# A change to a kernel

A Trainium2 kernel in Tile. Each change is traced through the code before it is run; then its result is given, and at the end why.

## The inputs

From the reference program:

~~~python
D_MODEL = 1024
BATCH = 1
SEQ = 1024
DEPTH = 1
DEC_BATCH = 8
DEC_SEQ = 1
PAST_LEN = 8192
PAGE_SIZE = 128
H_A = 8
HD_A = 64
D_A = H_A * HD_A
A_PATTERNS = ((128, 1), (512, 4), (2048, 16))
W_A = 2048
A_BLOCK = 128
H_B = 8
KV_B = 2
HD_B = 64
D_B = H_B * HD_B
W_B = 128
H_C = 4
HD_C = 128
D_C = H_C * HD_C
N_MEM = 256
NUM_BUCKETS = 32
MAX_DISTANCE = 2048
EPS = 1e-6
IN_SIZES = (D_A, D_A, D_A, D_A,
            D_B, KV_B * HD_B, KV_B * HD_B, D_B,
            D_C, D_C,
            D_MODEL, D_MODEL, D_MODEL)
IN_WIDTH = sum(IN_SIZES)
kernel_name = "hybrid_dilated_swa_memory_decoder_step"
_drawn_inputs = setup_inputs
def setup_inputs(seed: int = 0) -> dict:
    key = jax.random.key(seed)
    ks = jax.random.split(key, 32)
    f32 = jnp.float32
    def nrm(k, shape, scale=1.0):
        return jax.random.normal(k, shape, f32) * scale
    wa_buf = min(W_A, PAST_LEN)
    wb_buf = min(W_B, PAST_LEN)
    return {
        "x_prompt": nrm(ks[0], (BATCH, SEQ, D_MODEL)),
        "x_sample": nrm(ks[1], (DEC_BATCH, DEC_SEQ, D_MODEL)),
        "mem_prompt": nrm(ks[2], (BATCH, N_MEM, D_MODEL)),
        "cache_a_k": nrm(ks[3], (DEPTH, DEC_BATCH, wa_buf, H_A, HD_A)),
        "cache_a_v": nrm(ks[4], (DEPTH, DEC_BATCH, wa_buf, H_A, HD_A)),
        "cache_b_k": nrm(ks[5], (DEPTH, DEC_BATCH, wb_buf, KV_B, HD_B)),
        "cache_b_v": nrm(ks[6], (DEPTH, DEC_BATCH, wb_buf, KV_B, HD_B)),
        "cache_mem_k": nrm(ks[7], (DEPTH, DEC_BATCH, N_MEM, H_C, HD_C)),
        "cache_mem_v": nrm(ks[8], (DEPTH, DEC_BATCH, N_MEM, H_C, HD_C)),
        "rel_bias": nrm(ks[9], (NUM_BUCKETS, H_A + H_B), 0.5),
        "ln_g": 1.0 + nrm(ks[10], (DEPTH, D_MODEL), 0.05),
        "w_in": nrm(ks[11], (DEPTH, D_MODEL, IN_WIDTH), D_MODEL ** -0.5),
        "gq_a": 1.0 + nrm(ks[12], (DEPTH, HD_A), 0.05),
        "gk_a": 1.0 + nrm(ks[13], (DEPTH, HD_A), 0.05),
        "gq_b": 1.0 + nrm(ks[14], (DEPTH, HD_B), 0.05),
        "gk_b": 1.0 + nrm(ks[15], (DEPTH, HD_B), 0.05),
        "gq_c": 1.0 + nrm(ks[16], (DEPTH, HD_C), 0.05),
        "gk_c": 1.0 + nrm(ks[17], (DEPTH, HD_C), 0.05),
        "sinks_b": nrm(ks[18], (DEPTH, H_B), 0.5),
        "mem_ln_g": 1.0 + nrm(ks[19], (DEPTH, D_MODEL), 0.05),
        "w_mem_kv": nrm(ks[20], (DEPTH, D_MODEL, 2 * D_C), D_MODEL ** -0.5),
        "w_br_a": nrm(ks[21], (DEPTH, D_A, D_MODEL), D_A ** -0.5),
        "w_br_b": nrm(ks[22], (DEPTH, D_B, D_MODEL), D_B ** -0.5),
        "w_br_c": nrm(ks[23], (DEPTH, D_C, D_MODEL), D_C ** -0.5),
        "w_out": nrm(ks[24], (DEPTH, D_MODEL, D_MODEL), D_MODEL ** -0.5),
    }
def setup_inputs(seed=0):
    import zlib
    import numpy as np
    out = dict(_drawn_inputs(seed))
    spreads = {}
    factors = {'gq_a': 8.0, 'gq_b': 8.0, 'gq_c': 8.0, 'sinks_b': 64.0}
    for name, (base, spread) in spreads.items():
        noise = np.random.default_rng([zlib.crc32(name.encode()), seed]).standard_normal(out[name].shape)
        drawn = base * np.exp(spread * noise) if base else spread * noise
        out[name] = jnp.asarray(drawn.astype(out[name].dtype))
    for name, factor in factors.items():
        out[name] = (out[name] * factor).astype(out[name].dtype)
    return out
~~~

## The kernel

This version passes the check below. Parts that the changes do not touch are left out, as marked.

~~~python
import math
from collections import deque
import numpy as np
import concourse.bass as bass
import concourse.tile as tile
from concourse import mybir
from concourse.masks import make_identity
F32 = mybir.dt.float32
F32R = mybir.dt.float32r
AF = mybir.ActivationFunctionType
ALU = mybir.AluOpType
AX = mybir.AxisListType
PSUM = bass.MemoryType.PSUM
DRAM = bass.MemoryType.DRAM
P = 128
NS = 8
NP = 1024
NT = NP + NS
CH = NT // 3
NEG = -1.0e30
EPS = 1e-6
SC_C = 128 ** -0.5
PARTS = ((0, 0), (0, 1), (1, 0))
AHEAD_FIRST, AHEAD = 3, 3
SPLIT_FIRST, SPLIT = 3, 2
AHEAD_LAST, SPLIT_LAST = 4, 3
BUSY, BUSY_SAMPLES = 3000.0, 3500.0
# ... lines 28 to 34 stand in the diff
REP_AT = (0, 384, 897)
TAB_B, TAB_A = 768, 1281
ORDER = np.arange(NP).reshape(8, 32, 4).transpose(0, 2, 1).reshape(-1)
PLACE = np.argsort(ORDER)
def ap(t, off, dims):
    return bass.AP(tensor=t.tensor, offset=t.offset + off, ap=dims)
def free(a):
    n = 1
    for _, c in a.ap[1:]:
        n *= c
    return n
def _nat(x):
    return x[:, :NP].rearrange("p (k r i) -> p k r i", r=4, i=32)
def _res(x):
    return x[:, :NP].rearrange("p (r k i) -> p k r i", r=4, i=32)
class Pace:
    def __init__(self):
        self.t = dict(tensor=0.0, scalar=0.0, vector=0.0, gpsimd=0.0, sync=0.0, hw=0.0, dma=0.0)
# ... lines 53 to 55 left out
        self.held = dict(vector=deque(maxlen=6), gpsimd=deque(maxlen=6))
# ... lines 57 to 133 left out
class Kern:
# ... lines 135 to 140 left out
        self.waiting = []
# ... lines 142 to 145 left out
        self.rb = {}
        self.begun = False
        self.start = True
        self.wide = deque([("D", 2), ("O", 2), ("Sc", 1), ("D", 2), ("O", 2), ("M", 1)])
    def name(self, s):
        self.n += 1
        return f"{s}_{self.n}"
    def slab(self, dt=F32, nm="s"):
        return self.slabs.tile([P, NT], dt, name=self.name(nm), tag="S", bufs=SLABS)
    def small(self, shape, tag, bufs, dt=F32):
        return self.smalls.tile(shape, dt, name=self.name(tag), tag=tag, bufs=bufs)
    def ps(self, tag, bufs):
        t = self.psums.tile([P, 512], F32, name=self.name("ps" + tag), tag=tag, bufs=bufs)
        self.banks.setdefault(tag, deque([None] * bufs)).append(t.tensor.name)
        self.banks[tag].popleft()
        return t
    def bank(self, tag="T", n=1):
# ... lines 163 to 169 stand in the diff
    def psT(self):
        return self.ps("T", 2)
    def dram(self, shape, dt=F32, nm="d"):
        return self.drams.tile(shape, dt, name=self.name(nm))
    def ok(self, *tiles):
        now = self.pace.t["tensor"]
        return all(self.pace.ready.get(t.tensor.name, 0.0) <= now for t in tiles)
    def when(self, tiles, f, *a, banks=0, soon=False):
        self.waiting.append((self.tick_no, tiles, f, a, banks, soon))
    def after(self, flag, f, *a):
        if flag in self.flags:
            f(*a)
        else:
            self.when([], self.after, flag, f, *a, soon=True)
    def idle(self, busy=BUSY):
        t = self.pace.t
        return self.duos is None or not self.begun or max(t["vector"], t["scalar"]) <= t["tensor"] + busy
    def tick(self):
# ... lines 188 to 196 left out
        todo, self.waiting = self.waiting, []
        for w in todo:
            t, tiles, f, a, banks, soon = w
            if t < self.tick_no and (soon or self.idle()) and self.ok(*tiles) and self.bank("T", banks):
# ... lines 201 to 212 left out
    def round(self, out, in_):
        t = self.pace.t
        if t["gpsimd"] <= t["scalar"]:
            self.nc.gpsimd.tensor_scalar(out, in_, 1.0, 0.0, op0=ALU.mult, op1=ALU.add)
        else:
            self.nc.scalar.activation(out, in_, AF.Copy)
    def rest(self, out, in_, lead, bias=0.0):
        t = self.pace.t
        pool = self.wi > 5 and t["gpsimd"] + 1.1 * free(in_) + bias < t["vector"]
# ... lines 222 to 256 left out
    def wnext(self):
        i = self.wi
        if self.wr == i < self.wh and self.ok(self.wsp[i][0]):
            self.wahead(0, 0, i + 1)
        if self.wh == i < self.wd and self.ok(self.wraw[i]):
            self.wahead(0, i + 1, 0)
    def wpump(self):
        self.wahead(self.wi + self.wdepth, 0, 0)
        if self.wr < self.wh and (self.start and self.wr <= self.wi or self.ok(self.wsp[self.wr][0])):
            self.wahead(0, 0, self.wr + 1)
        if self.wh < min(self.wi + self.wsoon, self.wd) and self.ok(self.wraw[self.wh]):
# ... lines 268 to 271 left out
    def fm(self, ps, w, rhs, nk, c0, c1, halves=True):
        n = 3 * nk
        for j, (x, y, k) in enumerate(self.order(nk)):
            self.nc.tensor.matmul(ps[:, :c1 - c0], w[x][:, k * P:(k + 1) * P], rhs[k][y][:, c0:c1], start=j == 0, stop=j == n - 1)
            if halves and j == n // 2 - 1:
                yield
    def setup(self):
# ... lines 279 to 289 left out
        for _ in range(WARM):
# ... lines 291 to 299 left out
        nc.vector.tensor_scalar(self.gq[:, 0:1], self.vec[:, 16:17], 0.125, None, op0=ALU.mult)
        nc.vector.tensor_scalar(self.gq[:, 1:2], self.vec[:, 18:19], 0.125, None, op0=ALU.mult)
        self.nsink = self.small([P, 8], "nsink", 1)
        nc.vector.tensor_scalar(self.nsink, self.vec[:, 24:32], -1.0, None, op0=ALU.mult)
# ... lines 304 to 313 left out
    def bias_tables(self):
        nc = self.nc
        self.tab = self.dram([8, OH_COLS], nm="tab")
        self.rep = [self.dram([8, 32, 384], nm="rep") for _ in REP_AT]
# ... lines 318 to 348 left out
    def mem_split(self, j):
        nc = self.nc
        h, l = self.slab(F32R, "mh"), self.slab(F32R, "ml")
        for k in range(4):
# ... lines 353 to 356 left out
            nc.vector.scalar_tensor_tensor(l[:, s], r, g, h[:, s].bitcast(F32), op0=ALU.mult, op1=ALU.subtract)
            self.mhl.append((h[:, s], l[:, s]))
    def w_first(self):
# ... lines 360 to 366 left out
        def split(half):
            s = slice(half * 512, half * 512 + 512)
            self.nc.gpsimd.tensor_scalar(hi[:, s], raw[:, s], 1.0, 0.0, op0=ALU.mult, op1=ALU.add)
            self.nc.vector.tensor_sub(lo[:, s], raw[:, s], hi[:, s].bitcast(F32))
        return load, split
    def mem_squares(self):
        nc = self.nc
        sq = [self.slab(F32, "ms") for _ in range(2)]
# ... lines 375 to 382 left out
    def rstd(self, acc, c0, n, m, scratch, flag):
# ... lines 384 to 389 left out
        nc.scalar.activation(r[:m, :n], p[:m, :n], AF.Sqrt, bias=self.eps[:m], scale=1.0 / 1024)
        nc.vector.reciprocal(r[:m, :n], r[:m, :n])
        d = acc[:, scratch:scratch + n * m]
        nc.vector.tensor_tensor(d[:m].rearrange("p (j t) -> p j t", j=n), self.ident[:m, None, :m].to_broadcast([m, n, m]),
                                r[:m, :n, None].to_broadcast([m, n, m]), op=ALU.mult)
        self.when([acc], self.rstd_row, d, n, m, r, flag, soon=True)
    def rstd_row(self, d, n, m, r, flag):
# ... lines 397 to 399 left out
        self.flags.add(flag)
    def mem_phase(self):
# ... lines 402 to 420 left out
        def sums(sh, sl):
# ... lines 422 to 427 left out
            rs = self.small([P, CH], "st", 1)
            nc.scalar.activation(rs[:4, :256], pk[:4, :256], AF.Sqrt, bias=self.eps[:4], scale=1.0 / 128)
# ... lines 430 to 435 left out
        def bc(sc):
            rbk = self.slab(F32, "rbk")
            nc.sync.dma_start(out=rbk[:, :1024], in_=ap(sc, 0, [[0, P], [1, 1024]]))
            self.when([rbk], fin, rbk, soon=True)
        def fin(rbk):
            nc.vector.scalar_tensor_tensor(kraw[:, :1024], kraw[:, :1024], self.vec[:, 21:22], rbk[:, :1024], op0=ALU.mult, op1=ALU.mult)
            nc.sync.dma_start(out=io["o_mk"], in_=kraw[:, :1024])
            self.mkh, self.mkl = self.slab(F32R, "mkh"), self.slab(F32R, "mkl")
            nc.scalar.activation(self.mkh[:, :1024], kraw[:, :1024], AF.Copy)
            nc.vector.tensor_sub(self.mkl[:, :1024], kraw[:, :1024], self.mkh[:, :1024].bitcast(F32))
            self.flags.add("mk")
        self.need("mrb")
        row, rb = self.rb.pop("mrb")
        nc.vector.tensor_tensor(k3, k3, row[:, None, :256].to_broadcast([P, 4, 256]), op=ALU.mult)
# ... lines 450 to 453 left out
        ds = [self.ps("O", 2) for _ in range(2)]
# ... lines 455 to 470 left out
    def x_part(self, c, i):
        t = self.slab(F32, "x")
        n = min(3, 8 - 3 * i)
        self.nc.sync.dma_start(out=t[:, :n * CH].rearrange("p (k t) -> p k t", k=n),
                               in_=ap(self.io["xT"], 3 * i * P * NT + c * CH, [[NT, P], [P * NT, n], [1, CH]]))
# ... lines 476 to 479 left out
    def x_squares(self, c, x, q=()):
        q = list(q)
        for i in range(len(q), 3):
            n = CH * min(3, 8 - 3 * i)
# ... lines 484 to 493 left out
    def x_sum(self, c, x, q):
# ... lines 495 to 497 left out
        nc.vector.tensor_add(a[:, :2 * CH], a[:, :2 * CH], q[2][:, :2 * CH])
        nc.vector.tensor_add(a[:, :CH], a[:, :CH], a[:, CH:2 * CH])
        nc.vector.tensor_add(a[:, :CH], a[:, :CH], a[:, 2 * CH:])
        self.when([a], self.rstd, a, 0, 4, 86, CH, ("xrb", c), soon=True)
# ... lines 502 to 506 left out
    def x_norm(self, c, x, k0):
        nc = self.nc
        if ("xrb", c) not in self.flags or k0 == 0 and not self.ok(self.rb["xrb", c][0]):
            self.when([], self.x_norm, c, x, k0, soon=True)
            return
        rb = self.rb["xrb", c][0][:, :CH]
        if not self.h:
            self.h = [(self.slab(F32R, "hh"), self.slab(F32R, "hl")) for _ in range(8)]
        s = slice(c * CH, (c + 1) * CH)
        k1 = k0 + NORM[c]
        ts = [(k, x[k // 3][:, k % 3 * CH:(k % 3 + 1) * CH]) for k in range(k0, k1)]
        for i in range(len(ts) + 1):
            if i < len(ts):
                k, t = ts[i]
                nc.vector.scalar_tensor_tensor(t, t, self.vec[:, k:k + 1], rb, op0=ALU.mult, op1=ALU.mult)
# ... lines 522 to 529 left out
        self.flags.add(("h", c))
        if c == 2:
            self.when([self.oh[0]], self.bias_tables, soon=True)
    def normed(self, gains, hd, done, chunk_major=False):
# ... lines 534 to 539 left out
        def sums(ti, c, sh, sl, ss):
            for x, t in enumerate((sh, sl)):
                o = (126 if per == 2 else 254) - (32 * c + per * ti)
                nc.tensor.matmul(ss[:, :CH], self.sel[:, o:o + P], t,
# ... lines 544 to 546 left out
        def stats(ss):
            rs = self.small([P, CH], "st", 1)
            n = 64 + nr
            nc.scalar.activation(rs[:n], ss[:n, :CH], AF.Sqrt, bias=self.eps[:n], scale=1.0 / hd)
            nc.vector.reciprocal(rs[:n], rs[:n])
            self.flags.add(("stats", self.groups))
            self.when([rs], rows, rs, soon=True)
        def rows(rs):
            sc = self.dram([nr, NT])
            for c in range(3):
                nc.sync.dma_start(out=sc[:, c * CH:(c + 1) * CH], in_=rs[32 * c:32 * c + nr])
            self.when([sc], bc, sc, 0, soon=True)
        def bc(sc, ti):
            rb = self.slab(F32, "rb")
            self.spread(rb, sc, per * ti * NT, NT, per)
            self.when([rb], fin, rb, sc, ti)
        def fin(rb, sc, ti):
            if ti + 1 < nt:
                self.when([], bc, sc, ti + 1, soon=True)
            nc.vector.scalar_tensor_tensor(raws[ti], raws[ti], gains[ti], rb, op0=ALU.mult, op1=ALU.mult)
            done(ti, raws[ti])
        def unit(ti, c, w):
# ... lines 569 to 571 left out
            yield from self.fm(d, w, self.h, 8, c * CH, (c + 1) * CH)
            s = slice(c * CH, (c + 1) * CH)
            t = self.slab(F32R, "sq")
            sh, sl = t[:, :CH], t[:, CH:2 * CH]
            t = None
            sq = self.small([P, CH], "c1", 2)
            nc.scalar.activation(sh, d[:, :CH], AF.Square)
            nc.scalar.activation(raw[:, s], d[:, :CH], AF.Copy)
            nc.gpsimd.tensor_mul(sq, raw[:, s], raw[:, s])
            nc.gpsimd.tensor_sub(sl, sq, sh.bitcast(F32))
            if ss is None:
# ... lines 583 to 590 left out
            for c in range(3):
                self.need(("h", c))
                for ti in range(nt):
                    if c == 0:
                        ws.append(self.wget())
                        raws.append(self.slab(F32, "raw"))
                    yield from unit(ti, c, ws[ti])
        else:
            for ti in range(nt):
                w = self.wget()
                raws.append(self.slab(F32, "raw"))
                for c in range(3):
                    yield from unit(ti, c, w)
    def z_tile(self, mixer, t):
        nc = self.nc
        w = self.wget()
        sz = self.slab(F32, "sz")
        for c in range(3):
            d = self.ps("D", 2)
            yield from self.fm(d, w, self.h, 8, c * CH, (c + 1) * CH)
            tz = self.small([P, CH], "c1", 2)
            nc.scalar.activation(tz, d[:, :CH], AF.Tanh, scale=0.5)
            nc.vector.scalar_tensor_tensor(sz[:, c * CH:(c + 1) * CH], tz, 1.0, d[:, :CH], op0=ALU.add, op1=ALU.mult)
            yield
        nc.gpsimd.tensor_copy(self.zs[:, mixer * 4 + t, :], sz[:, NP:NT])
        nc.sync.dma_start(out=self.zsc[mixer, t], in_=sz[:, :NP])
    def va_phase(self):
        nc, io = self.nc, self.io
        self.vsc = self.dram([8, P, NP], nm="vhl")
        self.vsr = self.dram([8, NP, P], nm="vhl")
        def turn(t, v, g, hs):
            if not hs:
                hs = [self.slab(F32R, "vhl") for _ in range(2)]
            p = self.psT()
            for j in range(4):
                nc.tensor.transpose(p[:, j * P:(j + 1) * P], v[:, (4 * g + j) * P:(4 * g + j + 1) * P], self.ident)
            for hh in range(2):
                x = hs[hh][:, g * 512:(g + 1) * 512].rearrange("p (b x d) -> p b x d", b=4, x=2)
                pv = p.rearrange("p (b k d) -> p b k d", b=4, k=2)[:, :, hh]
                nc.scalar.activation(x[:, :, 0], pv, AF.Copy)
                nc.vector.tensor_sub(x[:, :, 1], pv, x[:, :, 0].bitcast(F32))
            if g == 0:
                self.when([], turn, t, v, 1, hs, banks=1)
                return
            for hh in range(2):
                h, x = 2 * t + hh, hs[hh][:, :NP].bitcast(F32)
                nc.sync.dma_start(out=self.vsc[h], in_=x)
                for r in range(4):
                    nc.sync.dma_start(out=ap(self.vsr, (h * NP + r) * P, [[4 * P, 32], [P * P, 8], [1, P]]),
                                      in_=x[32 * r:32 * r + 32].rearrange("p (b c) -> p b c", b=8))
            self.flags.add(("va", t))
        for t in range(4):
            w = self.wget()
            v = self.slab(F32, "va")
            for c in range(3):
                d = self.ps("D", 2)
                yield from self.fm(d, w, self.h, 8, c * CH, (c + 1) * CH)
                nc.scalar.activation(v[:, c * CH:(c + 1) * CH], d[:, :CH], AF.Copy)
                yield
            nc.sync.dma_start(out=io["o_va"][t], in_=v)
# ... lines 651 to 657 stand in the diff
            except StopIteration:
                self.duos = None
# ... lines 660 to 693 stand in the diff
        a = slice(hh * 64, hh * 64 + 64)
        b = slice(64 - hh * 64, 128 - hh * 64)
        nc.scalar.activation(t[a, :NP], q[a, :NP], AF.Copy)
        nc.vector.tensor_sub(t[b, :NP], q[a, :NP], t[a, :NP].bitcast(F32))
        return t
    def split_k(self, k, hh):
        nc = self.nc
        kh, kl = self.slab(F32R, "kh"), self.slab(F32R, "kl")
        a = slice(hh * 64, hh * 64 + 64)
        b = slice(64 - hh * 64, 128 - hh * 64)
        nc.scalar.activation(kh[a, :NP], k[a, :NP], AF.Copy)
        nc.vector.tensor_sub(kl[a, :NP], k[a, :NP], kh[a, :NP].bitcast(F32))
        nc.sync.dma_start(out=kh[b, :NP].bitcast(F32), in_=kh[a, :NP].bitcast(F32))
        nc.sync.dma_start(out=kl[b, :NP].bitcast(F32), in_=kl[a, :NP].bitcast(F32))
        return kh, kl
    def stream(self):
        todo = deque(self.heads_c() + self.heads_b() + self.heads_a())
        cur = None
        while todo or cur:
            if cur is None:
# ... lines 714 to 721 left out
            for i, d in enumerate(cur.duos()):
                yield d
                if nxt is None and i >= cur.lead and todo and todo[0].ready():
                    nxt = todo.popleft()
                    nxt.prep()
            cur.done()
            cur = nxt
    def heads_c(self):
        K, nc = self, self.nc
        class Head:
            lead = 1
            def __init__(self, h):
                self.h = h
            def ready(self):
                return ("qc", self.h) in K.flags and "mk" in K.flags
            def prep(self):
                q = K.qc.pop(self.h)
                self.q = K.slab(F32R, "qh"), K.slab(F32R, "ql")
                nc.scalar.activation(self.q[0][:, :NP], q[:, :NP], AF.Copy)
                nc.vector.tensor_sub(self.q[1][:, :NP], q[:, :NP], self.q[0][:, :NP].bitcast(F32))
            def duos(self):
                st = K.small([P, 2, 8], "stc", 2)
                o = K.slab(F32, "oc")
                for d in range(4):
                    yield DuoC(K, self.h, d, self.q, st, o)
            def done(self):
                self.q = None
        return [Head(h) for h in range(4)]
    def chain_c(self, h, st, o):
        nc = self.nc
        w = self.small([P, 8], "wc", 2)
        nc.vector.reciprocal(w, st[:, 1])
        nc.vector.tensor_scalar(w, w, 0.25, None, op0=ALU.mult)
        self.when([w], self.row_chain, w, 8, 2, h, [o], 1, banks=1)
    def row_chain(self, w, n, mixer, t, os, rows):
        nc = self.nc
        p = self.psT()
        nc.tensor.transpose(p[:n, :P], w, self.ident)
        r = self.small([32, P], "wr", 1)
        nc.scalar.activation(r[:n], p[:n, :P], AF.Copy)
        sc = self.dram([n, P])
        nc.sync.dma_start(out=sc, in_=r[:n])
# ... lines 764 to 785 left out
    def row_out(self, mixer, t, o):
        self.nc.sync.dma_start(out=self.ysc[mixer, t], in_=o[:, :NP])
        self.flags.add(("y", mixer, t))
    def heads_b(self):
        K = self
        class Head:
# ... lines 792 to 796 left out
            def prep(self):
                t, hh = divmod(self.h, 2)
                if self.h == 0:
                    K.kbs = [K.split_k(K.kb, 0)]
                    K.vb_turn()
                if self.h == 3:
                    K.kbs.append(K.split_k(K.kb, 1))
                    K.kb = None
                self.q2 = K.split_q(K.qb[t], hh)
                if hh:
                    K.qb[t] = None
                if self.h % 4 == 0:
                    K.bias_b, b = K.slab(F32, "bias"), K.slab(F32, "bn")
                    K.bias_tiles(b[:, :NP], 2, self.h, 4)
                    K.bias_turn(K.bias_b[:, :NP], b[:, :NP])
                self.bias = K.bias_b[:, 256 * (self.h % 4):256 * (self.h % 4) + 256]
                if self.h == 7:
                    K.bias_b = None
            def duos(self):
                t, hh = divmod(self.h, 2)
                if hh == 0:
                    K.stb, K.ob = K.small([P, 8, 2, 2], "stb", 2), K.slab(F32, "ob")
                for d in range(4):
                    yield DuoN(K, self.q2, K.kbs[t // 2], self.bias, d, K.stb[:, 2 * d:2 * d + 2, hh], hh, K.vbs[t // 2], K.ob, K.nsink[:, self.h:self.h + 1],
                               (lambda t=t, st=K.stb, o=K.ob: K.when([st], K.chain_b, t, st, o)) if hh == 1 and d == 3 else None)
            def done(self):
                self.q2 = self.bias = None
                if self.h == 3:
                    K.kbs[0] = None
                if self.h == 7:
                    K.kbs = K.vbs = None
        return [Head(h) for h in range(8)]
    def chain_b(self, t, st, o):
        nc = self.nc
        e = self.small([P, 2, 8], "eb", 2)
        for hh in range(2):
            h = 2 * t + hh
            nc.scalar.activation(e[:, hh], st[:, :, hh, 0], AF.Exp, bias=self.vec[:, 24 + h:25 + h], scale=1.0)
        w = self.small([P, 2, 8], "wb", 2)
        for hh in range(2):
            nc.vector.tensor_add(e[:, hh], e[:, hh], st[:, :, hh, 1])
        nc.vector.reciprocal(w, e)
        nc.vector.tensor_scalar(w, w, 0.25, None, op0=ALU.mult)
        self.when([w], self.row_chain, w.rearrange("p h b -> p (h b)"), 16, 1, t, [o], 2, banks=1)
    def heads_a(self):
        K = self
        class Head:
# ... lines 844 to 847 left out
                return ("qa", self.h // 2) in K.flags and ("va", self.h // 2) in K.flags
            def prep(self):
                t, hh = divmod(self.h, 2)
                self.q2 = K.split_q(K.qa[t], hh)
                self.k2 = K.split_k(K.ka[t], hh)
                if hh:
                    K.qa[t] = K.ka[t] = None
                self.v = [K.v_load(self.h, 0)]
                if hh == 0:
                    K.bias_a, b = K.slab(F32, "bias"), K.slab(F32, "bn")
                    K.bias_tiles(b[:, :512], 0, self.h, 2)
                    K.bias_tiles(K.bias_a[:, 512:1024], 1, self.h, 2)
                    K.bias_turn(K.bias_a[:, :512], b[:, :512])
                self.bias = [K.bias_a[:, 256 * j:256 * j + 256] for j in (hh, 2 + hh)]
                if self.h == 7:
                    K.bias_a = None
            def duos(self):
                t, hh = divmod(self.h, 2)
                if hh == 0:
                    K.flags.add(("abegin", t))
                    K.sta = [K.small([P, 4, 2, 2, 2], "sta", 4) for _ in range(2)]
                    K.oa = [K.slab(F32, "oa") for _ in range(2)]
                for d in range(4):
                    yield DuoN(K, self.q2, self.k2, self.bias[0], d, K.sta[0][:, 2 * (d % 2):2 * (d % 2) + 2, d // 2, hh], hh, self.v[0],
                               K.oa[0], 3.0e38, None)
                    if d == 0:
                        self.v.append(K.v_load(self.h, 1))
                        self.qr = K.slab(F32R, "qr")
                        K.nc.gpsimd.tensor_copy(_res(self.qr), _nat(self.q2))
                for d in range(4):
                    yield DuoR(K, self.qr, self.k2, self.bias[1], d, K.sta[1][:, d, :, hh], hh, self.v[1], K.oa[1], 3.0e38,
                               (lambda t=t, st=K.sta, o=K.oa: K.when(st, K.chain_a, t, st, o)) if hh == 1 and d == 3 else None)
            def done(self):
                self.q2 = self.qr = self.k2 = self.v = self.bias = None
        return [Head(h) for h in range(8)]
    def v_load(self, h, s):
        nc = self.nc
        v = self.slab(F32R, "v")
        vf = v[:, :NP].bitcast(F32)
        if s == 0:
            nc.sync.dma_start(out=vf, in_=self.vsc[h])
# ... lines 889 to 893 left out
    def chain_a(self, t, st, o):
        nc = self.nc
        sc = self.dram([P, 32])
        nc.sync.dma_start(out=sc, in_=st[0].rearrange("p j b h q -> p (j b h q)"))
        self.when([sc], self.chain_a2, t, st, o, sc, soon=True)
    def chain_a2(self, t, st, o, sc):
# ... lines 900 to 904 left out
        self.when([rn], self.chain_a3, t, st, o, rn)
    def chain_a3(self, t, st, o, rn):
        nc = self.nc
        rr = st[1].rearrange("p r b h q -> p (r b h) q")
# ... lines 909 to 921 left out
        for s in range(2):
            for hh in range(2):
                nc.vector.scalar_tensor_tensor(w[:, s, hh], e[:, s].rearrange("p (r b h) -> p r b h", r=4, b=2)[:, :, :, hh], 0.25,
                                               m4[:, :, :, hh], op0=ALU.mult, op1=ALU.mult)
        self.when([w], self.row_chain, w.rearrange("p s h r b -> p (s h r b)"), 32, 0, t, o, 2, banks=1)
    def sample(self, mixer, t, nh, q, k, v, ksrc, vsrc, tabcol, sink):
# ... lines 928 to 931 left out
        n = nk + 1 if k is not None else nk
# ... lines 933 to 936 left out
        late = self.duos is None
# ... lines 938 to 947 left out
        if k is not None:
# ... lines 949 to 956 left out
        L = row[:2 * NS, :385] if late else self.small([2 * NS, 385], "sL", 1)
        if tabcol is not None:
            nc.sync.dma_start(out=L[:, :n], in_=ap(self.tab, 2 * t * OH_COLS + tabcol, [[0, NS], [OH_COLS, 2], [1, n]]))
# ... lines 960 to 964 left out
        for i in range(npat):
# ... lines 966 to 969 left out
            nc.vector.tensor_reduce(lg[:, i], kt[:, :NP].rearrange("p (x d) -> p x d", x=nx), AX.X, ALU.add)
# ... lines 971 to 976 left out
        yield lg, L
# ... lines 978 to 982 left out
        if k is not None:
            nc.tensor.matmul(pt[:nx, nk:n], qk.rearrange("p b h -> p (b h)"), self.ones[:, 0:1], start=True, stop=True,
                             skip_group_check=True)
        sc = 1.0 if tabcol is not None else SC_C
        st = self.small([2 * NS, 4], "sst", 2)[:nx]
        if tabcol is not None:
            nc.vector.tensor_tensor(L[:nx, :n], pt[:nx, :n], L[:nx, :n], op=ALU.add)
        else:
            nc.vector.tensor_copy(L[:nx, :n], pt[:nx, :n])
        nc.vector.tensor_reduce(st[:, 0:1], L[:nx, :n], AX.X, ALU.max)
        if sink is not None:
            nc.vector.tensor_tensor(st[:, 0:1], st[:, 0:1], sink, op=ALU.max)
        nc.vector.tensor_scalar(st[:, 1:2], st[:, 0:1], -sc, None, op0=ALU.mult)
        yield st, L
        nc.scalar.activation(L[:nx, :n], L[:nx, :n], AF.Exp, bias=st[:, 1:2], scale=sc, accum_out=st[:, 2:3])
        if sink is not None:
            nc.scalar.activation(st[:, 3:4], sink, AF.Exp, bias=st[:, 1:2], scale=1.0)
        yield st, L
        if sink is not None:
            nc.vector.tensor_add(st[:, 2:3], st[:, 2:3], st[:, 3:4])
        nc.vector.reciprocal(st[:, 2:3], st[:, 2:3])
        nc.vector.tensor_scalar(L[:nx, :n], L[:nx, :n], st[:, 2:3], 0.25, op0=ALU.mult, op1=ALU.mult)
        yield L,
        dp = [self.dram([nh, NS, P]) for _ in range(npat)]
        for i in range(npat):
            nc.sync.dma_start(out=ap(dp[i], 0, [[P, NS], [NS * P, nh], [1, P]]), in_=L[:nx, i * P:(i + 1) * P])
        ds = dp[0]
        if k is not None:
            ds = self.dram([2, NS])
            nc.sync.dma_start(out=ap(ds, 0, [[1, NS], [NS, 2], [1, 1]]), in_=L[:nx, nk:n])
        yield tuple(dp) + (ds,)
        og = self.small([P, 4, NS], "sog", 2)
        if k is not None:
# ... lines 1016 to 1022 left out
        for i in range(npat):
# ... lines 1024 to 1027 left out
            nc.vector.tensor_reduce(og[:, i], vt[:, :NP].rearrange("p (b k) -> p b k", b=NS), AX.X, ALU.add)
# ... lines 1029 to 1034 left out
        if k is not None:
# ... lines 1036 to 1038 left out
        self.flags.add(("ys", mixer, t))
# ... lines 1040 to 1064 left out
    def vb_tile(self):
# ... lines 1066 to 1068 left out
        for c in range(3):
            d = self.ps("D", 2)
            yield from self.fm(d, w, self.h, 8, c * CH, (c + 1) * CH)
            nc.scalar.activation(v[:, c * CH:(c + 1) * CH], d[:, :CH], AF.Copy)
# ... lines 1073 to 1076 left out
        self.flags.add("vb")
    def vb_turn(self):
        nc = self.nc
        self.vbs = [self.slab(F32R, "vb") for _ in range(2)]
        for g in range(2):
# ... lines 1082 to 1084 left out
            for kv in range(2):
                v = self.vbs[kv][:, g * 512:(g + 1) * 512].rearrange("p (b x d) -> p b x d", b=4, x=2)
                pv = p.rearrange("p (b k d) -> p b k d", b=4, k=2)[:, :, kv]
                nc.scalar.activation(v[:, :, 0], pv, AF.Copy)
                nc.vector.tensor_sub(v[:, :, 1], pv, v[:, :, 0].bitcast(F32))
        self.vb = None
    def y_fetch(self, mixer):
# ... lines 1092 to 1104 left out
        def split(t, r):
# ... lines 1106 to 1109 left out
            if None not in y:
                self.flags.add(("yhl", mixer))
# ... lines 1112 to 1115 left out
    def gate(self, x, mt):
# ... lines 1117 to 1119 left out
        for c in range(3):
            d = self.dense()
            yield from self.fm(d, w, self.h, 8, c * CH, (c + 1) * CH)
            nc.scalar.activation(sg[:, c * CH:(c + 1) * CH], d[:, :CH], AF.Tanh, scale=0.5)
# ... lines 1124 to 1129 left out
    def m_split(self, mt, c):
        nc = self.nc
        s = slice(c * CH, (c + 1) * CH)
# ... lines 1133 to 1139 left out
    def branch(self, x, last):
# ... lines 1141 to 1146 left out
        for mt in range(8):
# ... lines 1148 to 1152 left out
            for c in range(3):
                d = self.dense()
                yield from self.fm(d, w, y, 4, c * CH, (c + 1) * CH, halves=False)
                s = slice(c * CH, (c + 1) * CH)
                nc.vector.scalar_tensor_tensor(sg[:, s], sg[:, s], 1.0, d[:, :CH], op0=ALU.add, op1=ALU.mult)
                if x < 2:
                    nc.gpsimd.tensor_add(m[:, s], m[:, s], sg[:, s])
                if last and mt > 5:
                    for _ in range(3):
# ... lines 1162 to 1164 left out
    def out_phase(self):
# ... lines 1166 to 1171 left out
        for mt in range(8):
            w = self.wget()
            xr, nxt = nxt, load(mt + 1) if mt < 7 else None
            for c in range(3):
                s = slice(c * CH, (c + 1) * CH)
# ... lines 1177 to 1179 left out
                yield from self.fm(d, w, self.mhl, 8, c * CH, (c + 1) * CH)
                nc.vector.tensor_tensor(xr[:, s], d[:, :CH], xr[:, s], op=ALU.add)
# ... lines 1182 to 1205 left out
    def main(self):
# ... lines 1207 to 1228 left out
        def done_c(i, t):
            nc.gpsimd.tensor_copy(self.qs[:, 8 + i], t[:, NP:NT])
            self.qc[i] = t
            self.flags.add(("qc", i))
        def done_b(i, t):
            if i == 0:
# ... lines 1235 to 1237 left out
                self.flags.add("kb")
            else:
                nc.gpsimd.tensor_copy(self.qs[:, 4 + i - 1], t[:, NP:NT])
                self.qb[i - 1] = t
                self.flags.add(("qb", i - 1))
        def qk_a(t):
            def done_a(i, x):
# ... lines 1245 to 1247 left out
                else:
# ... lines 1249 to 1251 left out
                    self.flags.add(("qa", t))
# ... lines 1253 to 1265 left out
        def plan():
            while (jobs or fill) and len(self.W) - self.wi < 2:
                if jobs and (jobs[0][1] is None or jobs[0][1] in self.flags):
                    j = jobs.popleft()
                elif fill:
                    j = fill.popleft()
                elif todo:
# ... lines 1273 to 1283 left out
        for _ in self.normed([vec[:, 20:21]] * 4, 128, done_c, True):
# ... lines 1285 to 1288 left out
        while todo:
            if len(fill) < 4 and not self.ys_:
                self.y_fetch(2)
            for _ in todo.popleft()():
# ... lines 1293 to 1300 left out
        for x in (2, 1, 0):
            yield from self.branch(x, x == 0)
        yield from self.out_phase()
    def run(self):
        tc = self.tc
        with tc.tile_pool(name="slabs", bufs=1) as self.slabs, tc.tile_pool(name="smalls", bufs=1) as self.smalls, \
                tc.tile_pool(name="psums", bufs=1, space=PSUM) as self.psums, \
                tc.tile_pool(name="drams", bufs=1, space=DRAM) as self.drams, tc.manual_schedule():
            self.qc, self.qb, self.qa, self.ka, self.sz = {}, {}, {}, {}, {}
            self.ysc = {(x, t): self.dram([P, NP], nm="y") for x in range(3) for t in range(4)}
            self.gsc = {(x, t): self.dram([P, NT], nm="g") for x in range(3) for t in range(8)}
            self.zsc = {(x, t): self.dram([P, NP], nm="z") for x in range(3) for t in range(4)}
            self.weights()
            self.setup()
            self.qs = self.small([P, 12, NS], "qs", 1)
            self.ks_a = self.small([P, 4, NS], "ksa", 1)
            self.vs_a = self.small([P, 4, NS], "vsa", 1)
            self.ks_b = self.small([P, NS], "ksb", 1)
# ... lines 1319 to 1325 stand in the diff
            rows = []
            def more():
                for x in smp:
                    if callable(x):
                        rows.append([x(), ()])
                        return
                    yield x
            def samp():
                if not rows:
                    rows.append([more(), ()])
                elif len(rows) == 1 and self.duos is None:
                    rows.append([more(), ()])
                for r in list(rows):
                    for _ in range(1 if self.duos else 2):
                        if r[1] is not None and self.ok(*r[1]):
                            r[1] = next(r[0], None)
                    if r[1] is None:
                        rows.remove(r)
            g = self.main()
            self.side = [self.rope, samp]
            for _ in g:
                self.tick()
class Duo:
    carry = False
    prev = None
    def at(self, b, half):
        c = 256 * b + 128 * half
        return self.L[:, c:c + P]
    def turn(self, src, slot):
        self.K.nc.tensor.transpose(self.pt[:, slot * P:(slot + 1) * P], src, self.K.ident)
    def t_prev(self):
        self.pt = self.K.psT()
        if self.prev:
            self.turn(self.prev.at(1, 1), self.pslot)
            self.prev.L = None
    def t(self):
# ... lines 1362 to 1364 left out
        if not self.carry:
            self.L = None
        z = [s for s, _, _ in z] + ([self.pslot] if self.prev else [])
        self.rng = slice(min(z) * P, (max(z) + 1) * P)
    def hi(self):
        t = self.K.slab(F32R, "p")
        self.ph, self.pl = t[:, :512], t[:, 512:1024]
        self.K.nc.scalar.activation(self.ph[:, self.rng], self.pt[:, self.rng], AF.Copy)
    def lo(self):
        self.K.nc.vector.tensor_sub(self.pl[:, self.rng], self.pt[:, self.rng], self.ph[:, self.rng].bitcast(F32))
        self.pt = None
    def prod(self, po, c, v, blk, slot, n, start=False, stop=False):
        out, rng = po[:, c * P:(c + n) * P], slice(slot * P, (slot + n) * P)
        for i, m in enumerate((self.ph, self.pl)):
            self.K.nc.tensor.matmul(out, v[:, blk * P:(blk + 1) * P], m[:, rng], start=start and i == 0, stop=stop and i == 1, skip_group_check=True)
    def pv_prev(self):
        p = self.prev
        self.prod(p.po, 3 if p.d % 2 else 1, p.v, 2 * p.d + 1, self.pslot, 1, stop=p.d % 2 == 1)
        self.end_prev()
    def end_prev(self):
        p, self.prev = self.prev, None
# ... lines 1386 to 1390 left out
        K = self.K
# ... lines 1392 to 1399 left out
    def fin(self):
        self.ph = self.pl = None
        for p in self.over:
            self.close(p)
        self.over = None
class Flush(Duo):
    pslot = 0
    def __init__(self, K):
        self.K, self.over = K, []
    def s(self):
        self.L = self.prev.L
# ... lines 1411 to 1414 left out
    def pv(self):
        self.pv_prev()
class DuoN(Duo):
    carry = True
    def __init__(self, K, q2, k2, bias, d, st, hh, v, o, init, end):
        self.K, self.q2, self.k2, self.bias, self.d, self.st, self.hh, self.v, self.o, self.init, self.end = \
            K, q2, k2, bias, d, st, hh, v, o, init, end
        self.over = []
        self.pslot = 0 if d else 1
    def uses(self):
        return (self.q2,) + tuple(self.k2) + (self.bias, self.v)
    def qblk(self, b):
        j = 2 * self.d + b
        return self.q2[:, j * P:(j + 1) * P]
    def kblk(self, k, b):
        j = 2 * self.d + b
        if j == 0:
            return k[:, 0:P], 128, 128
        return k[:, (j - 1) * P:(j + 1) * P], 0, 256
    def s(self):
        nc = self.K.nc
        self.ps = self.K.ps("Sc", 1)
        for b in range(2):
            for i, k in enumerate(self.k2):
                a, c, n = self.kblk(k, b)
# ... lines 1440 to 1446 stand in the diff
            nc.vector.tensor_tensor_reduce(out=L[:, s], in0=self.ps[:, s], in1=self.bias[:, c:c + n], scale=-1.0, scalar=self.init,
                                           op0=ALU.add, op1=ALU.min, accum_out=self.st[:, b, 0:1])
            nc.scalar.activation(L[:, s], L[:, s], AF.Exp, bias=self.st[:, b, 0:1], scale=-1.0, accum_out=self.st[:, b, 1:2])
        self.ps = None
    def slots(self):
        return ([(1, 0, 0)] if self.d else []) + [(2, 0, 1), (3, 1, 0)]
    def pv(self):
        d, p, K = self.d, self.prev, self.K
        mine = p is not None and p.o is self.o and p.hh == self.hh and p.d == d - 1
        if p and not mine:
            self.pv_prev()
        if d % 2:
            self.po = K.po
            if mine:
                self.prod(self.po, 1, self.v, 2 * d - 1, 0, 2)
                self.end_prev()
            else:
                self.prod(self.po, 2, self.v, 2 * d - 1, 1, 1)
            self.prod(self.po, 2, self.v, 2 * d, 2, 2)
            K.po = None
        else:
            if mine:
                self.pv_prev()
            self.po = K.po = K.ps("O", 2)
            self.prod(self.po, 0, self.v, 2 * d, 2, 2, start=True)
            if d:
                self.prod(self.po, 0, self.v, 2 * d - 1, 1, 1)
class DuoR(DuoN):
    carry = False
# ... lines 1476 to 1478 left out
    def qblk(self, b):
        return self.q2[:, self.d * 256 + b * P:self.d * 256 + (b + 1) * P]
# ... lines 1481 to 1488 left out
    def pv(self):
        if self.prev:
            self.pv_prev()
        K, d = self.K, self.d
        if d % 2 == 0:
            K.po = K.ps("O", 2)
        self.po = K.po
        c = 2 * (d % 2)
        self.prod(self.po, c, self.v, 2 * d, 0, 2, start=True)
        self.prod(self.po, c + 1, self.v, 2 * d + 1, 2, 1, stop=True)
        if d % 2:
            K.po = None
            self.over.append(self)
class DuoC(Duo):
    def __init__(self, K, h, d, q, st, o):
        self.K, self.h, self.d, self.q, self.st, self.o = K, h, d, q, st, o
    def uses(self):
        return tuple(self.q) + (self.K.mkh, self.K.mkl)
    def s(self):
        K, nc = self.K, self.K.nc
        self.ps = K.ps("Sc", 1)
        qh, ql = self.q
        m = slice(self.h * 256, (self.h + 1) * 256)
        for b in range(2):
            s = slice((2 * self.d + b) * P, (2 * self.d + b + 1) * P)
            for i, (x, y) in enumerate(((qh, K.mkh), (qh, K.mkl), (ql, K.mkh))):
# ... lines 1515 to 1521 stand in the diff
        for b in range(2):
            j = 2 * self.d + b
            s = slice(256 * b, 256 * b + 256)
            nc.scalar.activation(L[:, s], self.ps[:, s], AF.Exp, bias=m[:, b:b + 1], scale=SC_C, accum_out=self.st[:, 1, j:j + 1])
        self.ps = None
    def slots(self):
        return [(0, 0, 0), (1, 1, 0), (2, 0, 1), (3, 1, 1)]
    def pv(self):
        K, nc = self.K, self.K.nc
        if self.d % 2 == 0:
            K.po = K.ps("O", 2)
        self.po = K.po
        c0 = 256 * (self.d % 2)
        i = 0
        for kb in range(2):
            vs = slice(kb * 512 + self.h * P, kb * 512 + (self.h + 1) * P)
            rng = slice(kb * 256, (kb + 1) * 256)
            for a, m in ((K.mvh, self.ph), (K.mvh, self.pl), (K.mvl, self.ph)):
                nc.tensor.matmul(self.po[:, c0:c0 + 256], a[:, vs], m[:, rng], start=i == 0, stop=i == 5, skip_group_check=True)
                i += 1
        self.ph = self.pl = None
    def fin(self):
        K = self.K
        if self.d % 2 == 1:
            c = 512 * (self.d // 2)
            K.nc.scalar.activation(self.o[:, c:c + 512], self.po, AF.Copy)
        self.po = None
        if self.d == 3:
            K.when([self.st], K.chain_c, self.h, self.st, self.o)
# ... lines 1551 to 1555 left out
def _bias_consts():
    oh = np.zeros((33, OH_COLS), np.float32)
    for s, c in enumerate(REP_AT):
        for x in range(384):
            e = 255 - x
            dist = e * (4 if s == 1 else 1)
            if s == 0:
                mult = int(0 <= dist <= 128)
            elif s == 1:
                mult = int(0 <= dist <= 512) + int(dist >= 0 and dist % 16 == 0)
            else:
                mult = int(0 <= dist < 128)
            if mult:
                oh[_bucket(np.array(dist)), c + x] = 1.0
                oh[32, c + x] = np.float32(math.log(mult))
# ... lines 1571 to 1589 left out
def _layout(i):
# ... lines 1591 to 1614 left out
    k2 = np.concatenate([bk[:, :, :, None], bk[:, :, :, None]], 3)
    a["cbk"] = np.ascontiguousarray(k2.transpose(2, 1, 0, 3, 4)).reshape(2, P, 1024)
# ... lines 1617 to 1649 left out
~~~

## The check

Each version is built for the chip and then run in the instruction-level simulator with its race detector on. The run must end, and the outputs must be finite and agree with the reference within bounds. A version can fail by a data race, a semaphore race, a deadlock, NaN or inf, wrong values, a read of memory that it has not written, or a refusal by the build. The simulator fills memory that was never written with NaN and refuses most reads of bytes that still belong to an earlier tile. Tile gives a tile its slot at its first write; tiles of one tag take their slots in the order in which the code first writes them, while other ready work may be reordered; a deadlock over slots is found when the kernel is built. The race detector takes semaphore waits and drains, with what follows from them, as order. Queue order serves between TensorE's matmuls and transposes, except in the row-tile case below; on another engine it does not order a compute instruction's write after an earlier compute instruction's read, whatever the distance. It also counts as data races, when nothing orders them, two engines on one PSUM bank and 32-partition quadrant, reads included; two matmuls from different row tiles of one tiling mode into one bank and quadrant; and two Pool instructions in which different Q7 cores both read or both write the same 16 partitions, the cores being counted from each operand's start partition. A wait on an engine's compute instruction covers its earlier compute instructions. Most reads of SBUF or PSUM bytes last written under another tensor's name are refused, padding included.

## Change 1, to the kernel above

~~~diff
--- before.py
+++ after.py
@@ -28,7 +28,7 @@
 POOL_LATE_W, POOL_LATE_H = 750.0, -500.0
 NORM = (8, 4, 4)
 WARM = 6
-SLABS = 47
+SLABS = 46
 OH_COLS = 3 * 384 + 385 + 129
 OH_SLABS = ((0, 897), (897, 769))
 SEGS = ((0, 0, 384, 0), (0, 384, 384, 0), (0, 768, 129, 8), (1, 0, 384, 8), (1, 384, 385, 0))
@@ -163,7 +163,7 @@
         b = self.banks.get(tag)
         return b is None or all(self.pace.used.get(x, 0.0) <= self.pace.t["tensor"] for x in list(b)[:n])
     def dense(self):
-        if self.duos is None and self.pipe == (None, None):
+        if self.duos is None and self.pipe == (None,) * 4:
             self.wide.rotate(-1)
             return self.ps(*self.wide[0])
         return self.ps("D", 2)
@@ -651,7 +651,7 @@
             nc.gpsimd.tensor_copy(self.vs_a[:, t], v[:, NP:NT])
             self.when([v], turn, t, v, 0, None, banks=1)
     def rope(self):
-        p1, p2 = self.pipe
+        p0, p1, p2, p3 = self.pipe
         if self.next is None and self.duos:
             try:
                 self.next = next(self.duos)
@@ -660,34 +660,35 @@
         new = self.next
         if new and not self.ok(*new.uses()):
             new = None
-        if p1 and not self.ok(p1.L) or p2 and not self.ok(p2.pl):
+        if p1 and not self.ok(p1.L) or p3 and not self.ok(p3.pl):
             return
         if new:
             self.next = None
             self.begun = True
-        elif p1 and p1.carry:
+        elif p0 and p0.carry:
             new = Flush(self)
-        if not (new or p1 or p2):
+        if not (new or p0 or p1 or p2 or p3):
             return
-        if new and p1 and p1.carry:
-            new.prev = p1
+        if new and p0 and p0.carry:
+            new.prev = p0
         if p1:
             p1.t_prev()
         if new:
             new.s()
         if p1:
             p1.t()
-        if p2:
-            p2.pv()
+        if p3:
+            p3.pv()
         if p1:
             p1.hi()
         if new:
             new.soft()
+            new.q = new.q2 = new.k2 = new.bias = None
         if p1:
             p1.lo()
-        if p2:
-            p2.fin()
-        self.pipe = (new, p1)
+        if p3:
+            p3.fin()
+        self.pipe = (new, p0, p1, p2)
     def split_q(self, q, hh):
         nc = self.nc
         t = self.slab(F32R, "q2")
@@ -1319,7 +1320,7 @@
             self.vs_b = self.small([P, NS], "vsb", 1)
             self.zs = self.small([P, 12, NS], "zs", 1)
             self.ys = self.small([P, 12, NS], "ys", 1)
-            self.pipe = (None, None)
+            self.pipe = (None,) * 4
             self.next = None
             self.duos = self.stream()
             smp = self.samples()
@@ -1440,7 +1441,7 @@
                 nc.tensor.matmul(self.ps[:, 256 * b + c:256 * b + c + n], self.qblk(b), a, start=i == 0, stop=i == 1)
     def soft(self):
         nc = self.K.nc
-        L = self.L = self.K.small([P, 512], "L", 2)
+        L = self.L = self.K.small([P, 512], "L", 3)
         for b in range(2):
             _, c, n = self.kblk(self.k2[0], b)
             s = slice(256 * b + c, 256 * b + c + n)
@@ -1515,7 +1516,7 @@
                 nc.tensor.matmul(self.ps[:, 256 * b:256 * b + 256], x[:, s], y[:, m], start=i == 0, stop=i == 2)
     def soft(self):
         K, nc = self.K, self.K.nc
-        L = self.L = K.small([P, 512], "L", 2)
+        L = self.L = K.small([P, 512], "L", 3)
         m = K.small([P, 2], "mc", 2)
         nc.vector.tensor_reduce(m, self.ps.rearrange("p (b k) -> p b k", b=2), AX.X, ALU.max)
         nc.vector.tensor_scalar(m, m, -SC_C, None, op0=ALU.mult)
~~~

### Trace

1. The diff, hunk by hunk.
   - `SLABS` goes 47 to 46: tag "S", each slab [128, 1032] fp32, 4128 bytes per partition.
   - `dense` tests `self.pipe` against four Nones.
   - `rope` unpacks p0..p3. Transposes stay on p1, `pv`/`fin` move to p3, `prev` comes from p0, operand references are dropped after `soft`, and the pipe shifts by four.
   - `run` starts `self.pipe` with four Nones.
   - Both `soft` methods take tag "L" with 3 buffers instead of 2.

2. Distances. `self.pipe = (new, p0, p1, p2)` means that at call i p0 is duo i-1, p1 is i-2, p2 is i-3 and p3 is i-4. Before, p1 was i-1 and p2 was i-2. So a score tile waits one more call before its transposes, and P@V follows the transposes by two calls instead of one. At call 0 only `new` exists; call 1 has new and p0; call 2 first runs `t_prev`, `t`, `hi`, `lo`; call 4 first runs `pv`. At the end the pipe empties by shifting Nones. The return test `not (new or p0 or p1 or p2 or p3)` covers all four, so no duo is stranded.

3. Do three "L" buffers suffice? Each is written first in `soft`. With DuoN, `carry = True` keeps L until the successor's `t_prev`. At call i, `p1.t_prev()` is run by duo i-2 and reads `self.prev.at(1, 1)`, where prev is duo i-3, then sets `self.prev.L = None`. This precedes `new.soft()`. Live before `soft` are L of i-2 and i-1; L of i takes the slot of i-3. At i=3: duo 1 turns duo 0's block, duo 0's slot is freed, and duo 3 takes it. Three fit exactly, and the slot's wait covers the TensorE transposes, which are queued before it. For DuoC and DuoR the last read of L is in their own `t`, earlier still.

4. Is the carry still handed to the right duo? `new.prev = p0` gives the immediate predecessor, as `p1` did before. If no new duo is ready, `elif p0 and p0.carry: new = Flush(self)` puts the Flush directly behind it. Flush has `carry = False` by inheritance from Duo, so no second Flush follows. `Flush.s` takes `self.L = self.prev.L`, and the `ok(p1.L)` test therefore has a tile to look at. Closed.

5. P@V order. `pv` runs in pipe order, so `K.po = K.ps("O", 2)` on even d and `self.po = K.po` on odd d still alternate. For d=1 with `mine`, `p.d == d - 1` holds and the accumulator is that of duo 0, whose `pv` ran one call earlier. At d=7 of a C or A sequence nothing differs, as only the common delay changed. The start flags stay on the first matmul of each group in the bank, in the same TensorE order; the Trainium skill's PSUM page states that a start clears the bits of the whole bank in its quadrants, and no start has moved relative to another `pv`. "T" holds one tile between `t_prev` and `lo`, in one call. "Sc" is written in `s` and drained in `soft`, in one call.

6. Does the dropping line lose something used later? `new.q = new.q2 = new.k2 = new.bias = None` follows `soft`. DuoN reads `self.k2` and `self.bias` only in `uses`, `s` and `soft`. Its `slots` uses d; `pv` uses `self.v`, `self.o`, `self.hh`. DuoC's `pv` reads `K.mvh`, `K.mvl` and `self.ph`; `fin` reads `self.o`, `self.st`, `self.h`. The name `q` on a DuoN or a Flush is merely a new attribute. `t` shows no such operand in its printed lines. These drops clear the duo's own references to the query, key and bias slabs, while the head's own reference stays until `done`.

7. Slab demand. "p" is written in `hi` at call i+2 and dropped in `fin` at i+4 (DuoC drops in `pv`). `p1.hi()` comes after `p3.pv()`, the last reader of its p slab, so up to two p slabs live together for DuoN, against one before. V slabs are held two calls longer as well. For q2, qr, both k slabs and the bias, a duo's last access is in `s` or `soft`, as before. The limit fell by one. Whether the peak exceeds 46 needs the slabs of left-out lines; the total cannot be formed.

8. Space: minus 4128 bytes for the slab, plus 2048 for the third L, a net fall. Closed.

9. Statistics tiles with unchanged counts. "stc" has 2 buffers, one tile per C head of four duos. Head 0's last duo at call n gets `fin` at n+4, which queues `chain_c`; head 2's first `soft` is at n+5 when heads run back to back. Before, `fin` was at n+2. The entry needs `t < self.tick_no`, then `self.idle()` and `ok(st)`. Could the third stc be written before `chain_c` is emitted? That could be a slot cycle, because `chain_c` reads `st[:, 1]` of the slot. It depends on whether `rope` is called after the waiting loop in `tick`, and on idleness; those lines are left out. Heads also start only when `("qc", h)` is flagged, and these flags come through the chained `bc`/`fin` with a DMA apiece, which spaces the heads. Not established as a fault. "stb" has 8 duos between reuses, so about four calls remain; "sta" has 16 per pair.

10. `mc` is used within one `soft`. `self.pipe == (None,) * 4` matches the new tuple length, so `dense` reaches its wide rotation only after the drain, as before.

11. New engine neighbours: the same instructions are issued, each tile dependency still goes through Tile, and no manual wait is removed. A race has no place to arise, and no read precedes its write.

12. Forecast: a pass is likelier than not. The riskiest new access is the later read of L by `p1.t_prev()`, closed by the third "L" buffer and by that read preceding `soft`. The remaining danger is a slot deadlock, from 46 slabs with a second p slab, or from "stc" with its shortened slack; neither follows from the printed lines.

Verdict before the run: it passes the check (chance of passing: 60 in 100).

### Result

The version deadlocked.

~~~text
DeadlockException: Deadlock detected!
Tile stc_341_1712 (needed by I-1759, InstActivation from kernel.py::119) is waiting for a slot of tag 'stc' of pool 'smalls' (bufs=2); all of that tag's slots are held by stc_266_1309, stc_308_1521.
Tile psSc_359_1786 (needed by I-1787, InstMatmult from kernel.py::119) is waiting for a slot of tag 'Sc' of pool 'psums' (bufs=1); all of that tag's slots are held by psSc_349_1735.
If the tiles on a line above must be live at the same time, raise bufs= for their tag or give some of them another tag.
  line 1635, in kernel: with tile.TileContext(nc) as tc:
~~~

## Trying a fix

Step 9 found it: stc_341_1712, first written by I-1759, needs one of two slots held by stc_266_1309 and stc_308_1521. psSc_359_1786 waits behind psSc_349_1735. Every C head gets its own "stc" slot; "stb", also shortened by the later `fin`, gets a third.

~~~diff
--- before.py
+++ after.py
@@ -742,5 +742,5 @@
                 nc.vector.tensor_sub(self.q[1][:, :NP], q[:, :NP], self.q[0][:, :NP].bitcast(F32))
             def duos(self):
-                st = K.small([P, 2, 8], "stc", 2)
+                st = K.small([P, 2, 8], "stc", 4)
                 o = K.slab(F32, "oc")
                 for d in range(4):
@@ -817,5 +817,5 @@
                 t, hh = divmod(self.h, 2)
                 if hh == 0:
-                    K.stb, K.ob = K.small([P, 8, 2, 2], "stb", 2), K.slab(F32, "ob")
+                    K.stb, K.ob = K.small([P, 8, 2, 2], "stb", 3), K.slab(F32, "ob")
                 for d in range(4):
                     yield DuoN(K, self.q2, K.kbs[t // 2], self.bias, d, K.stb[:, 2 * d:2 * d + 2, hh], hh, K.vbs[t // 2], K.ob, K.nsink[:, self.h:self.h + 1],
~~~

With four C heads and four "stc" slots no head reuses one, so no first write waits for `chain_c`. The new slots are [P, 2, 8] and [P, 8, 2, 2] in fp32, 256 bytes per partition in all before padding, well inside the 2080 that the change leaves free. The main danger is a second slot deadlock: 46 slabs with two "p" slabs and later V releases, whose peak rests on left-out lines. The message names no "S" tile, which favours a pass. Chance of passing: 70 in 100.

The patched version deadlocked.

~~~text
DeadlockException: Deadlock detected!
Tile stb_760_4349 (needed by I-4397, InstCustomDveAnt from kernel.py::119) is waiting for a slot of tag 'stb' of pool 'smalls' (bufs=3); all of that tag's slots are held by stb_531_2901, stb_611_3404, stb_697_3945.
Tile psSc_777_4427 (needed by I-4428, InstMatmult from kernel.py::119) is waiting for a slot of tag 'Sc' of pool 'psums' (bufs=1); all of that tag's slots are held by psSc_768_4387.
If the tiles on a line above must be live at the same time, raise bufs= for their tag or give some of them another tag.
  line 1635, in kernel: with tile.TileContext(nc) as tc:
~~~

### A second try, on top of the first

The first fault is gone: no "stc" tile is named. The "stb" raise fell short of a fault it hid. stb_760_4349, needed by I-4397, finds stb_531_2901, stb_611_3404 and stb_697_3945 held; psSc_777_4427 waits behind psSc_768_4387. Four B pairs make four tiles, so the first pair's tile is still held 24 duos after its first use, though its last `fin` comes 12 calls before, even back to back. `chain_b` asks no bank and its `st` is long ready, so `idle()` likely holds it back. The gate `p1.L` now tests duo i-2, not i-1, so `rope` may queue another softmax while one is unfinished, and vector and scalar stay beyond `BUSY`. A repair must bound that backlog: test `p0.L`. More buffers alone would leave the other deferred work starved.

~~~diff
--- before.py
+++ after.py
@@ -661,5 +661,5 @@
         if new and not self.ok(*new.uses()):
             new = None
-        if p1 and not self.ok(p1.L) or p3 and not self.ok(p3.pl):
+        if p0 and not self.ok(p0.L) or p3 and not self.ok(p3.pl):
             return
         if new:
@@ -817,5 +817,5 @@
                 t, hh = divmod(self.h, 2)
                 if hh == 0:
-                    K.stb, K.ob = K.small([P, 8, 2, 2], "stb", 3), K.slab(F32, "ob")
+                    K.stb, K.ob = K.small([P, 8, 2, 2], "stb", 4), K.slab(F32, "ob")
                 for d in range(4):
                     yield DuoN(K, self.q2, K.kbs[t // 2], self.bias, d, K.stb[:, 2 * d:2 * d + 2, hh], hh, K.vbs[t // 2], K.ob, K.nsink[:, self.h:self.h + 1],
@@ -867,5 +867,5 @@
                 if hh == 0:
                     K.flags.add(("abegin", t))
-                    K.sta = [K.small([P, 4, 2, 2, 2], "sta", 4) for _ in range(2)]
+                    K.sta = [K.small([P, 4, 2, 2, 2], "sta", 6) for _ in range(2)]
                     K.oa = [K.slab(F32, "oa") for _ in range(2)]
                 for d in range(4):
~~~

The gate again holds a new duo until the previous softmax is done in the pace model, so `idle()` should open as in the passing kernel, while the four-deep pipe stays. Four "stb" slots serve four pairs, and "sta" gains a pair. All small tiles together add 640 bytes before padding, within 2080. The danger left is the slab peak under 46, with a second "p" and output slabs held longer; it rests on left-out lines and weighs heavily. Chance of passing: 60 in 100.

The patched version passed the check.

The run confirms that the patch cures the deadlock; it was not run on a chip. Four "stc" and four "stb" slots leave no reuse in either tag, so "A repair must bound that backlog" is false for the reported wait. That more buffers alone would leave other deferred work starved was tested by no run. "Step 9 found it" says too much: step 9 named the tag and the cycle, and ended with "Not established as a fault". The gate and "sta" were tested by no run alone, and the backlog is a guess. With `p0.L` the gate is again on the immediate predecessor, as before change 1, so `rope` no longer goes on while that softmax is unfinished; the later P@V and the 46 slabs remain; "wb" and "wc" keep two buffers behind a deferred `row_chain`.

## Why change 1 failed

By the stated check, a tag's slot is taken at first write, in code order, and `tc.manual_schedule()` keeps each engine's instructions in the order written, so here the reader that frees a slot must not stand, in its engine's order, behind the write that reuses it or behind work that waits for that write. Before the change, `fin` two calls after `new` left "stc" three calls of slack. With heads back to back, no printed line gives "stc" other protection than that slack: `chain_c` is only queued, its entry must also meet `idle()`, and nothing makes `soft` wait for it.

The second message shows the same rule at "stb". `chain_b` is queued through `K.when` without `soon`, and twelve calls or more after its duos ended it had evidently not been emitted. A count of calls is therefore no bound on a reader in a conditional queue: three slots merely moved the collision to the fourth pair. One slot for each tile ever made, four in either tag, removes the reuse. Why the entries waited so long rests on `idle()` and the left-out lines of `tick`; which part of the last patch would suffice alone is not run.

On a chip. The build stops while the instructions are being ordered, so no program exists and nothing reaches a chip.

The trace in hindsight. Step 9 reached the fault and let it go, leaning on the `("qc", h)` flags: "which spaces the heads". That was never checked. `ready` tests only that flag and "mk", and `if nxt is None and i >= cur.lead` takes a ready head during its predecessor, so heads may run back to back. The printed condition `(soon or self.idle())`, with `chain_c` queued without `soon`, shows that the chain may be put off, while `rope` tests only `new.uses()`, `p1.L` and `p3.pl`, never the statistics slots. One call of slack where three stood was reason to forecast a deadlock.

The same step passed over "stb" with "about four calls remain". The second run found a wait there even with a third buffer and twelve calls, so calls were the wrong measure for a deferred reader.

Step 5 speaks of "d=7 of a C or A sequence"; the loops are `for d in range(4)`. Step 7's extra live p slab was a second suspicion; no message names "S", and the patched version passes with four pipe places and 46 slabs.

To carry over. When a software pipeline gets longer, recount for every rotating tile the calls from the queuing of its last reader to the first write of the tile that reuses its slot. Where that reader sits in a conditional queue, the count is no bound: give each tile its own slot, make sure that the reader is emitted first, or add a test that holds the writer back until it is.
